# A change to a kernel

A Trainium2 kernel in Tile for eight cores. Each change is traced through the code before it is run; then its result is given, and at the end why.

## The inputs

From the reference program:

~~~python
D_MODEL = 1024
BATCH = 1
SEQ = 1024
DEPTH = 1
MIX_WIDTH = D_MODEL
POOL_WIDTH = MIX_WIDTH // 2
POOL_WINDOWS = (2, 4, 8, 16)
N_POOL_GROUPS = len(POOL_WINDOWS)
POOL_GROUP_DIM = POOL_WIDTH // N_POOL_GROUPS
ATTN_WIDTH = MIX_WIDTH - POOL_WIDTH
HEAD_DIM = 64
N_Q_HEADS = ATTN_WIDTH // HEAD_DIM
N_KV_HEADS = 2
GQA_GROUP = N_Q_HEADS // N_KV_HEADS
WINDOW = 128
BLOCK = 128
N_BUCKETS = 32
MAX_EXACT = N_BUCKETS // 2
MAX_DISTANCE = 128
IN_WIDTH = POOL_WIDTH + N_Q_HEADS * HEAD_DIM + 2 * N_KV_HEADS * HEAD_DIM
D_FF = -(-(8 * D_MODEL) // (3 * 256)) * 256
EPS = 1e-6
NEG_INF = -1e30
kernel_name = "hybrid_pool_swa_sink_t5bias_block"
_drawn_inputs = setup_float32
def setup_float32(seed: int = 0) -> dict:
    key = jax.random.key(0)
    ks = jax.random.split(key, 16)
    f32 = jnp.float32
    def w(k, shape, fan_in):
        return jax.random.normal(k, shape, f32) * (fan_in ** -0.5)
    def gain(k, shape):
        return 1.0 + 0.05 * jax.random.normal(k, shape, f32)
    return {
        "x": jax.random.normal(ks[0], (BATCH, SEQ, D_MODEL), f32),
        "g_pre_mix": gain(ks[1], (DEPTH, D_MODEL)),
        "w_in": w(ks[2], (DEPTH, D_MODEL, IN_WIDTH), D_MODEL),
        "w_pool": w(ks[3], (DEPTH, N_POOL_GROUPS, POOL_GROUP_DIM, POOL_GROUP_DIM), POOL_GROUP_DIM),
        "pool_scale": 1.0 + 0.1 * jax.random.normal(ks[4], (DEPTH, POOL_WIDTH), f32),
        "rel_bias": 0.5 * jax.random.normal(ks[5], (N_BUCKETS, N_Q_HEADS), f32),
        "sinks": 0.5 * jax.random.normal(ks[6], (DEPTH, N_Q_HEADS), f32),
        "w_out": w(ks[7], (DEPTH, MIX_WIDTH, D_MODEL), MIX_WIDTH),
        "g_post_mix": gain(ks[8], (DEPTH, D_MODEL)),
        "g_pre_ffn": gain(ks[9], (DEPTH, D_MODEL)),
        "w_gate": w(ks[10], (DEPTH, D_MODEL, D_FF), D_MODEL),
        "w_up": w(ks[11], (DEPTH, D_MODEL, D_FF), D_MODEL),
        "w_down": w(ks[12], (DEPTH, D_FF, D_MODEL), D_FF),
        "g_post_ffn": gain(ks[13], (DEPTH, D_MODEL)),
    }
def setup_float32(seed=0):
    import zlib
    import numpy as np
    out = dict(_drawn_inputs(seed))
    spreads = {}
    factors = {'sinks': 8.0}
    for name, (base, spread) in spreads.items():
        noise = np.random.default_rng([zlib.crc32(name.encode()), seed]).standard_normal(out[name].shape)
        drawn = base * np.exp(spread * noise) if base else spread * noise
        out[name] = __import__('jax').numpy.asarray(drawn.astype(out[name].dtype))
    for name, factor in factors.items():
        out[name] = (out[name] * factor).astype(out[name].dtype)
    return out
def setup_inputs():
    return {k: jnp.asarray(v).astype(jnp.bfloat16) for k, v in setup_float32(0).items()}
~~~

## The kernel

This version passes the check below.

~~~python
import math
import ml_dtypes
import numpy as np
import concourse.bass as bass
import concourse.tile as tile
from concourse import mybir
from concourse.libnrt import (
    PhysicalAddress,
    get_dma_mask_from_physical,
    logical_to_physical_core_id,
)
BF = mybir.dt.bfloat16
F32 = mybir.dt.float32
ALU = mybir.AluOpType
ACTF = mybir.ActivationFunctionType
ET = mybir.EngineType
NEG = -1e30
EPS = 1e-6
NF = 11
def input_shard_spec():
    return {
        "x": (None, ("core_a", "core_b", "hbm"), None),
        "w_gate": (None, None, "hbm"),
        "w_up": (None, None, "hbm"),
        "w_down": (None, None, "hbm"),
    }
def _bucket_onehot():
    onehot = np.zeros((32, 128), np.float32)
    for n in range(128):
        if n < 16:
            b = n
        else:
            b = min(16 + int(math.log(n / 16.0) / math.log(8.0) * 16.0), 31)
        onehot[b, 127 - n] = 1.0
    return onehot.astype(ml_dtypes.bfloat16)
def _core_table():
    p = np.arange(128)[:, None]
    n = np.arange(128)[None, :]
    t = np.full((8, 128, 2, 128), 0.0, np.float32)
    t[:, :, 0, :] = np.where(n > 127 - p, 0.0, NEG)
    t[:, :, 1, :] = np.where(n <= 127 - p, 0.0, NEG)
    t[0, :, 0, :] = NEG
    return t.astype(ml_dtypes.bfloat16)
def _band_tables():
    cur = np.zeros((8, 128, 4, 128), np.float32)
    prev = np.zeros((8, 32, 4, 128), np.float32)
    n = np.arange(128)
    for r in range(8):
        for s in range(4):
            w = (2, 4, 8, 16)[s]
            cnt = np.minimum(n + 1, w) if r == 0 else np.full(128, w)
            lag = n[None, :] - n[:, None]
            cur[r, :, s, :] = ((lag >= 0) & (lag < w)) / cnt[None, :] - (lag == 0)
            if r:
                prev[r, :, s, :] = ((lag[96:] + 128) < w) / cnt[None, :]
    return cur.astype(ml_dtypes.bfloat16), prev.astype(ml_dtypes.bfloat16)
def kernel(tc, ins, outs):
    nc = tc.nc
    out = outs[0]
    c_onehot = nc.inline_tensor(_bucket_onehot(), name="c_onehot")
    c_core = nc.inline_tensor(_core_table(), name="c_core")
    cur, prev = _band_tables()
    c_band = nc.inline_tensor(cur, name="c_band")
    c_bandp = nc.inline_tensor(prev, name="c_bandp")
    c_id = nc.inline_tensor(
        np.stack([np.eye(128), np.eye(128)[::-1]], 1).astype(ml_dtypes.bfloat16),
        name="c_id",
    )
    d_rb = nc.dram_tensor("d_rb", [256, 8], BF)
    with (
        tc.sbuf_pool(name="sb", bufs=1) as sb,
        tc.sbuf_pool(name="wk", bufs=2) as wk,
        tc.psum_pool(name="pp", bufs=8) as pp,
        tc.manual_schedule(),
    ):
        _kernel(tc, nc, ins, out, sb, wk, pp, c_onehot, c_core, c_band, c_bandp, c_id, d_rb)
def _send(tc, cc, plan, sem, acquire=None, senders=lambda r: range(8) if r == 0 else (), per=1):
    for arm in tc.SwitchCoreId([ET.Pool], n=512):
        rank = arm.logical % 8
        base = arm.logical - rank
        for tgt, o, i, *own in plan(rank):
            phys = logical_to_physical_core_id(base + tgt, arm.node_id_4)
            pa = PhysicalAddress.from_phys(phys)
            mask = get_dma_mask_from_physical(arm.pa.phys, phys)
            cc.remote_dma(o, i, remote_sem=own[0] if own else sem, pid=pa.pnc, routing_id=pa.rid,
                          dma_engine_mask=mask)
        if acquire is not None:
            total = 0
            for r in senders(rank):
                ps = logical_to_physical_core_id(base + r, arm.node_id_4)
                total += per * bin(get_dma_mask_from_physical(ps, arm.pa.phys)).count("1")
            if total:
                cc.wait_inc(sem, total, acquire=acquire if isinstance(acquire, list) else [acquire])
def _kernel(tc, nc, ins, out, sb, wk, pp, c_onehot, c_core, c_band, c_bandp, c_id, d_rb):
    x2d = ins["x"][0]
    win = ins["w_in"][0].rearrange("(c p) n -> p c n", p=128)
    def bank(nm):
        return pp.tile([128, 512], F32, name=nm, tag="ps")
    def after(ins_, on):
        tc.add_manual_dep(
            ins_.ins, on.ins.name,
            mybir.DependencyInfo(mybir.DependencyClass.Sync, mybir.DependencyReason.DATA),
            reason="paced load")
    h2T = sb.tile([128, 2, 8, 128], BF, name="h2T")
    x2o = sb.tile([128, 2, 512], BF, name="x2o")
    rxa = sb.tile([128, 2, NF, 128], BF, name="rxa")
    rxk = sb.tile([128, 3, 128], BF, name="rxk")
    rxu = sb.tile([128, 512], BF, name="rxu")
    rxs = sb.tile([128, 3, 1], F32, name="rxs")
    gat = sb.tile([128, 2, 4, 1024], BF, name="gat")
    ids = sb.tile([128, 2, 128], BF, name="ids")
    xt = sb.tile([128, 1024], BF, name="xt")
    wkv = sb.tile([128, 8, 256], BF, name="wkv")
    wq = sb.tile([128, 8, 512], BF, name="wq")
    wu = sb.tile([128, 8, 512], BF, name="wu")
    wout = sb.tile([128, 8, 1024], BF, name="wout")
    relb = sb.tile([32, 8], BF, name="relb")
    oneh = sb.tile([32, 128], BF, name="oneh")
    gr = sb.tile([8, 128], BF, name="gr")
    gr2 = sb.tile([12, 128], BF, name="gr2")
    snk = sb.tile([128, 8], BF, name="snk")
    cm = sb.tile([128, 2, 128], BF, name="cm")
    wpl = sb.tile([128, 4, 128], BF, name="wpl")
    gpm = sb.tile([128, 1024], BF, name="gpm")
    gpf = sb.tile([128, 512], BF, name="gpf")
    wg = sb.tile([128, 8, 1408], BF, name="wg")
    wup = sb.tile([128, 8, 1408], BF, name="wup")
    wdn = sb.tile([128, 2 * NF, 512], BF, name="wdn")
    wgv = ins["w_gate"][0].rearrange("(c p) n -> p c n", p=128)
    wuv = ins["w_up"][0].rearrange("(c p) n -> p c n", p=128)
    nc.sync.dma_start(out=xt[:], in_=x2d[:, :])
    nc.scalar.dma_start(out=oneh[:], in_=c_onehot[:])
    nc.gpsimd.dma_start(out=relb[:], in_=ins["rel_bias"][:, :])
    nc.sync.dma_start(out=ids[:], in_=c_id[:])
    nc.sync.dma_start(out=wkv[:], in_=win[:, :, 1024:1280])
    nc.sync.dma_start(out=wq[:, 0:4, 0:256], in_=win[:, 0:4, 512:768])
    t_pid = nc.tensor.partition_id()
    t_tp = t_pid % 2
    aoff = [nc.tensor.snap(t_tp * (NF * 128)), nc.tensor.snap(t_tp * (-NF * 128) + NF * 128)]
    nc.gpsimd.dma_start(out=gr[:], in_=ins["g_pre_mix"][0].rearrange("(c p) -> c p", p=128))
    p_pid = nc.gpsimd.partition_id()
    bandc = sb.tile([128, 4, 128], BF, name="bandc")
    bandp = sb.tile([128, 4, 128], BF, name="bandp")
    mhalf = sb.tile([128, 1], F32, name="mhalf")
    nc.vector.memset(mhalf[:], -0.5)
    ident, anti = ids[:, 0, :], ids[:, 1, :]
    warm = sb.tile([128, 1], F32, name="warm")
    nc.scalar.activation(warm[:], mhalf[:], ACTF.Exp)
    rps = bank("rps")
    wz = sb.tile([128, 512], BF, name="wz")
    nc.vector.memset(wz[:], 0.0)
    def warm_pe(n):
        wps = bank("wps")
        for _ in range(n):
            nc.tensor.matmul(wps[:], lhsT=wz[:, 0:128], rhs=wz[:], start=True, stop=True)
    warm_pe(3)
    nc.tensor.matmul(rps[:, 0:8], lhsT=oneh[:], rhs=relb[:], start=True, stop=True)
    rb = sb.tile([128, 8], BF, name="rb")
    xms = sb.tile([128, 2, 1], F32, name="xms")
    xjk = sb.tile([128, 1024], BF, name="xjk")
    nc.scalar.activation(xjk[:, 0:512], xt[:, 0:512], ACTF.Square, scale=1.0 / 32.0, accum_out=xms[:, 0, :])
    nc.vector.scalar_tensor_tensor(xjk[:, 512:1024], xt[:, 512:1024], 1.0 / 1024.0, xt[:, 512:1024],
                                   ALU.mult, ALU.mult, accum_out=xms[:, 1, :])
    nc.vector.tensor_copy(rb[:], rps[:, 0:8])
    last = []
    circ = sb.tile([128, 128, 8], BF, name="circ")
    bias1 = sb.tile([128, 4, 2, 128], BF, name="bias1")
    def load(o, i):
        d = nc.sync.dma_start(out=o, in_=i)
        if len(last) >= 3:
            after(d, last[-3])
        last.append(d)
        return d
    nc.sync.dma_start(out=d_rb[:].rearrange("(j p) h -> p j h", j=2),
                      in_=rb[:].unsqueeze(1).to_broadcast([128, 2, 8]))
    load(wq[:, 4:8, 0:256], win[:, 4:8, 512:768])
    load(wq[:, 0:4, 256:512], win[:, 0:4, 768:1024])
    nc.sync.dma_start(out=circ[:], in_=bass.AP(d_rb[:].tensor, 0, [[8, 128], [1, 1024]]))
    load(wq[:, 4:8, 256:512], win[:, 4:8, 768:1024])
    wo = ins["w_out"][0]
    def loads1(dep):
        after(load(wu[:, :, 0:256], win[:, :, 0:256]), dep)
        load(wu[:, :, 256:512], win[:, :, 256:512])
        wo_load(2)
        wo_load(3)
    def wo_load(j):
        return load(wout[:, 2 * j:2 * j + 2, :], wo[256 * j:256 * j + 256, :].rearrange("(c p) n -> p c n", p=128))
    def loads1b(dep):
        after(wo_load(0), dep)
        wo_load(1)
        return loads2()
    def loads2():
        load(gpm[:], ins["g_post_mix"][:, :].to_broadcast([128, 1024]))
        ffn_cols = [(a, a + 256 if a < 1280 else 1408) for a in range(0, 1408, 256)]
        ffn_pieces = []
        for a, b in ffn_cols:
            ffn_pieces += [(wg[:, :, a:b], wgv[:, :, a:b]), (wup[:, :, a:b], wuv[:, :, a:b])]
        for p in ffn_pieces:
            load(*p)
        pid = nc.sync.partition_id()
        s_tp = pid % 2
        for half in range(2):
            for a in range(0, NF, 4):
                b = min(a + 4, NF)
                r = (s_tp * 1408 if half == 0 else s_tp * -1408 + 1408) + a * 128
                load(wdn[:, half * NF + a:half * NF + b, :],
                     ins["w_down"][0][bass.ds(r, (b - a) * 128), :].rearrange("(c p) n -> p c n", p=128))
        load(gpf[:], ins["g_post_ffn"][:, bass.ds(s_tp * 512, 512)].to_broadcast([128, 512]))
        return pid
    gkf = sb.tile([128, 20], F32, name="gkf")
    nsnk = sb.tile([128, 8], F32, name="nsnk")
    def rstd_of(early, late, nm):
        e = wk.tile([128, 1], F32, name=f"e_{nm}", tag="e_rstd", bufs=4)
        r = wk.tile([128, 1], F32, name=f"r_{nm}", tag="r_rstd", bufs=4)
        nc.gpsimd.tensor_scalar_add(e[:], early, EPS)
        nc.gpsimd.tensor_tensor(e[:], late, e[:], ALU.add)
        nc.gpsimd.tensor_tensor(r[:], e[:], mhalf[:], ALU.pow)
        return r
    def sumsq(ap, n, nm, eng="act"):
        junk = wk.tile([128, n], BF, name=f"j_{nm}", tag=f"junk_{eng}{n}")
        ms = wk.tile([128, 1], F32, name=f"ms_{nm}", tag="ms", bufs=8)
        if eng == "act":
            nc.scalar.activation(junk[:], ap, ACTF.Square, scale=1.0 / 32.0, accum_out=ms[:])
        else:
            nc.vector.scalar_tensor_tensor(junk[:], ap, 1.0 / 1024.0, ap, ALU.mult, ALU.mult,
                                           accum_out=ms[:])
        return ms
    def mkdiag(r, nm):
        diag = wk.tile([128, 128], BF, name=f"dg_{nm}", tag="diag")
        nc.vector.tensor_scalar_mul(diag[:], ident, r[:])
        return diag
    def tp_pe(src, diag, nm, tpb):
        res = [bank(f"tp_{nm}{i}") for i in range(len(tpb))]
        for b, cs in enumerate(tpb):
            for j, c in enumerate(cs):
                nc.tensor.matmul(res[b][:, j * 128:(j + 1) * 128],
                                 lhsT=src[:, c * 128:(c + 1) * 128], rhs=diag[:],
                                 start=True, stop=True)
        return res
    def tp_ev(res, gsel, dst, tpb):
        for b, cs in enumerate(tpb):
            lo, n = cs[0], len(cs)
            if b % 2 == 0:
                nc.vector.tensor_tensor(
                    dst[:, lo:lo + n, :], res[b][:, 0:n * 128].rearrange("p (c n) -> p c n", c=n),
                    gkf[:, 8 * gsel + lo:8 * gsel + lo + n].unsqueeze(2).to_broadcast([128, n, 128]), ALU.mult)
            else:
                for j, c in enumerate(cs):
                    nc.scalar.activation(dst[:, c, :], res[b][:, j * 128:(j + 1) * 128],
                                         ACTF.Copy, scale=gkf[:, 8 * gsel + c:8 * gsel + c + 1])
    TPB = ((0, 1), (2, 3), (4, 5), (6, 7))
    hT = sb.tile([128, 8, 128], BF, name="hT")
    kvo = sb.tile([128, 3, 128], BF, name="kvo")
    qT = sb.tile([128, 4, 128], BF, name="qT")
    uN = sb.tile([128, 512], BF, name="uN")
    mixT = sb.tile([128, 8, 128], BF, name="mixT")
    def proj_q(v, qps, ks):
        for k in ks:
            for j in range(2):
                c = 2 * v + j
                nc.tensor.matmul(qps[:, j * 128:(j + 1) * 128],
                                 lhsT=wq[:, k, c * 128:(c + 1) * 128],
                                 rhs=hT[:, k, :], start=(k == 0 and j == 0), stop=(k == 7 and j == 1))
        if 7 in ks:
            nc.scalar.activation(qT[:, 2 * v:2 * v + 2, :],
                                 qps[:, 0:256].rearrange("p (a n) -> p a n", a=2), ACTF.Copy, scale=0.125)
    def proj_kv():
        kps, vps = bank("kps"), bank("vps")
        for k in range(8):
            nc.tensor.matmul(kps[:, 0:128], lhsT=wkv[:, k, 0:128], rhs=hT[:, k, :],
                             start=(k == 0), stop=(k == 7))
            nc.tensor.matmul(vps[:, 0:128], lhsT=hT[:, k, :], rhs=wkv[:, k, 128:256],
                             start=(k == 0), stop=(k == 7))
        nc.scalar.copy(kvo[:, 0, :], kps[:, 0:128])
        nc.scalar.copy(kvo[64:128, 1, :], kps[0:64, 0:128])
        e = nc.scalar.copy(kvo[0:64, 1, :], kps[64:128, 0:128])
        nc.vector.tensor_copy(kvo[:, 2, :], vps[:, 0:128])
        _send(tc, cc, lambda r: [((r + 1) % 8, rxk[:], kvo[:])], cc.sems[8])
        return e
    def halo_wait(sem, dst):
        _send(tc, cc, lambda r: [], sem, acquire=dst, senders=lambda r: ((r - 1) % 8,))
    def proj_u(ups, j):
        for k in range(8):
            nc.tensor.matmul(ups[:, j * 256:(j + 1) * 256], lhsT=hT[:, k, :],
                             rhs=wu[:, k, j * 256:(j + 1) * 256], start=(k == 0), stop=(k == 7))
    def u_ev(ups, eng):
        e = eng(uN[:], ups[:])
        _send(tc, cc, lambda r: [((r + 1) % 8, rxu[96:128, :], uN[96:128, :])], cc.sems[12])
        return e
    def band_mm():
        bp = bank("bp")
        for s in range(4):
            nc.tensor.matmul(bp[:, s * 128:(s + 1) * 128], lhsT=uN[:, s * 128:(s + 1) * 128],
                             rhs=bandc[:, s, :], start=(s == 0), stop=False)
        for s in range(4):
            nc.tensor.matmul(bp[:, s * 128:(s + 1) * 128], lhsT=rxu[96:128, s * 128:(s + 1) * 128],
                             rhs=bandp[96:128, s, :], start=False, stop=(s == 3))
        dT = wk.tile([128, 4, 128], BF, name="dT", tag="dT")
        nc.vector.tensor_copy(dT[:], bp[:].rearrange("p (s n) -> p s n", s=4))
        return dT
    def sc_args(i):
        kv, par = i // 2, i % 2
        return kv, par, slice(par * 64, (par + 1) * 64), kv ^ par
    def scores_bias(i):
        kv, par, ps, ab = sc_args(i)
        res = bank(f"sps{i}")
        h0 = 4 * kv + par
        rv = res[:].rearrange("p (a k n) -> p a k n", a=2, k=2)
        if kv:
            nc.tensor.matmul(res[:].rearrange("p (a n) -> p a n", a=2), lhsT=anti,
                             rhs=bias1[:, par:par + 3:2, :, :].rearrange("p a k n -> p a (k n)"),
                             start=True, stop=False)
        else:
            nc.tensor.matmul(rv, lhsT=anti, rhs=cm[:].unsqueeze(1).to_broadcast([128, 2, 2, 128]),
                             start=True, stop=False)
            for kb in range(2):
                nc.tensor.matmul(rv[:, :, kb, :], lhsT=anti,
                                 rhs=circ[:, :, h0:h0 + 3:2].rearrange("p n h -> p h n"),
                                 start=False, stop=False)
        return res
    def scores_own(i, res):
        kv, par, ps, ab = sc_args(i)
        for hp in range(2):
            nc.tensor.matmul(res[:, hp * 256 + 128:(hp + 1) * 256], lhsT=qT[ps, 2 * kv + hp, :],
                             rhs=kvo[ps, ab, :], start=False, stop=False)
    def scores_halo(i, res):
        kv, par, ps, ab = sc_args(i)
        for hp in range(2):
            nc.tensor.matmul(res[:, hp * 256:hp * 256 + 128], lhsT=qT[ps, 2 * kv + hp, :],
                             rhs=rxk[ps, ab, :], start=False, stop=(hp == 1))
    nsv = nsnk[:].rearrange("p (v h a) -> p v a h", h=2, a=2)
    class SM:
        pass
    def sm_new():
        o = SM()
        o.P = sb.tile([128, 8, 256], BF, name="P")
        o.m = sb.tile([128, 4, 2], F32, name="m")
        o.nm = sb.tile([128, 4, 2], F32, name="nm")
        o.es = sb.tile([128, 4, 2], F32, name="es")
        o.rs = sb.tile([128, 4, 2], F32, name="rs")
        o.PT = sb.tile([128, 4, 2, 2, 128], BF, name="PT")
        o.S = [None] * 4
        return o
    def sm_max(o, i):
        sl = o.S[i][:].rearrange("p (a n) -> p a n", a=2)
        sk = nsv[:, i // 2, i % 2, :]
        nc.vector.reduce_max(o.m[:, i, :], sl, axis=mybir.AxisListType.X)
        nc.vector.scalar_tensor_tensor(o.nm[:, i, :], o.m[:, i, :], -1.0, sk, ALU.mult, ALU.min)
        nc.gpsimd.tensor_sub(o.es[:, i, :], o.nm[:, i, :], sk)
    def sm_exp(o, i):
        for hp in range(2):
            nc.scalar.activation(o.P[:, 2 * i + hp, :], o.S[i][:, hp * 256:(hp + 1) * 256],
                                 ACTF.Exp, bias=o.nm[:, i, hp:hp + 1],
                                 accum_out=o.rs[:, i, hp:hp + 1])
        if i % 2:
            nc.scalar.activation(o.es[:, i - 1:i + 1, :], o.es[:, i - 1:i + 1, :], ACTF.Exp)
    def sm_fin(o, kv):
        rs = o.rs[:, 2 * kv:2 * kv + 2, :]
        nc.vector.tensor_add(rs, rs, o.es[:, 2 * kv:2 * kv + 2, :])
        nc.vector.reciprocal(rs, rs)
    def attn_pt(o, i, eng):
        pt = pp.tile([128, 2, 2, 128], BF, name=f"ptp{i}", tag="ps")
        for hp in range(2):
            for kb in range(2):
                nc.tensor.transpose(pt[:, kb, hp, :], o.P[:, 2 * i + hp, kb * 128:(kb + 1) * 128], ident)
        eng(o.PT[:, i], pt[:])
    mixN = sb.tile([128, 4, 2, 64], BF, name="mixN")
    def attn_pv(o, kv):
        po = pp.tile([128, 2, 2, 64], F32, name=f"po{kv}", tag="ps")
        for par in range(2):
            for hp in range(2):
                for kb in range(2):
                    nc.tensor.matmul(po[:, hp, par, :], lhsT=o.PT[:, 2 * kv + par, kb, hp, :],
                                     rhs=(rxk, kvo)[kb][:, 2, kv * 64:(kv + 1) * 64],
                                     start=(kb == 0), stop=(kb == 1))
        nc.vector.tensor_tensor(
            mixN[:, 2 * kv:2 * kv + 2, :, :], po[:],
            o.rs[:, 2 * kv:2 * kv + 2, :].rearrange("p a h -> p h a").unsqueeze(3).to_broadcast([128, 2, 2, 64]),
            ALU.mult)
    def mix_tp(kv, eng):
        tp = pp.tile([128, 2, 128], BF, name=f"mt{kv}", tag="ps")
        for c in range(2):
            nc.tensor.transpose(tp[:, c, :], mixN[:, 2 * kv + c, :, :].rearrange("p a n -> p (a n)"), ident)
        eng(mixT[:, 4 + 2 * kv:6 + 2 * kv, :], tp[:])
    def pool_mm(dT):
        mp = bank("mp")
        for s in range(4):
            nc.tensor.matmul(mp[:, s * 128:(s + 1) * 128], lhsT=wpl[:, s, :], rhs=dT[:, s, :],
                             start=True, stop=True)
        nc.vector.tensor_tensor(
            mixT[:, 0:4, :], mp[:].rearrange("p (s n) -> p s n", s=4),
            gkf[:, 16:20].unsqueeze(2).to_broadcast([128, 4, 128]), ALU.mult)
    mss = sb.tile([128, 3, 1], F32, name="mss")
    x2b = sb.tile([128, 1024], BF, name="x2b")
    aT = sb.tile([128, 2 * NF * 128], BF, name="aT")
    def at_of(p):
        return aT[:, p * NF * 128:(p + 1) * NF * 128].rearrange("p (j n) -> p j n", n=128)
    PC = tuple((i * 256, 256) for i in range(4))
    NP = len(PC)
    def outproj(mx, ks, pcs=range(NP)):
        for i in pcs:
            lo, n = PC[i]
            for k in ks:
                nc.tensor.matmul(mx[i][:, 0:n], lhsT=mixT[:, k, :], rhs=wout[:, k, lo:lo + n],
                                 start=(k == 4), stop=(k == 3))
    hs = [slice(0, 512), slice(512, 1024)]
    fgm = sb.tile([128, 1024], F32, name="fgm")
    mjk = sb.tile([128, 3, NP, 256], BF, name="mjk")
    st = sb.tile([128, 3, NP], F32, name="st")
    yv = sb.tile([128, 4], F32, name="yv")
    def mid_sq(mx, h):
        lo, n = PC[h]
        nc.scalar.activation(mjk[:, 0, h, 0:n], mx[h][:, 0:n], ACTF.Square, scale=1.0 / 32.0,
                             accum_out=st[:, 0, h:h + 1])
    def mid_fg(mx, h):
        lo, n = PC[h]
        nc.vector.tensor_tensor(fgm[:, lo:lo + n], mx[h][:, 0:n], gpm[:, lo:lo + n], ALU.mult)
    def mid_a(h):
        lo, n = PC[h]
        nc.scalar.activation(mjk[:, 1, h, 0:n], fgm[:, lo:lo + n], ACTF.Square, scale=1.0 / 32.0,
                             accum_out=st[:, 1, h:h + 1])
    def mid_b(h):
        lo, n = PC[h]
        nc.vector.scalar_tensor_tensor(mjk[:, 2, h, 0:n], fgm[:, lo:lo + n], 1.0 / 512.0, xt[:, lo:lo + n],
                                       ALU.mult, ALU.mult, accum_out=st[:, 2, h:h + 1])
    def mid():
        em = sb.tile([128, 1], F32, name="em")
        r = sb.tile([128, 1], F32, name="r_m")
        nc.gpsimd.tensor_scalar_add(em[:], st[:, 0, 0:1], EPS)
        for i in range(1, NP):
            nc.gpsimd.tensor_tensor(em[:], st[:, 0, i:i + 1], em[:], ALU.add)
        nc.gpsimd.tensor_tensor(r[:], em[:], mhalf[:], ALU.pow)
        u = sb.tile([128, 1], F32, name="u_m")
        nc.vector.reciprocal(u[:], em[:])
        nc.vector.reduce_sum(yv[:, 0:2], st[:, 1:3, :], axis=mybir.AxisListType.X)
        nc.vector.scalar_tensor_tensor(yv[:, 2:3], yv[:, 0:1], u[:], xe[:], ALU.mult, ALU.add)
        t = sb.tile([128, 1024], BF, name="t_m")
        for h in hs:
            nc.scalar.activation(t[:, h], fgm[:, h], ACTF.Copy, scale=r[:])
        nc.vector.scalar_tensor_tensor(yv[:, 3:4], yv[:, 1:2], r[:], yv[:, 2:3], ALU.mult, ALU.add)
        nc.vector.tensor_scalar_max(yv[:, 3:4], yv[:, 3:4], EPS)
        ry = sb.tile([128, 1], F32, name="ry")
        nc.gpsimd.tensor_tensor(ry[:], yv[:, 3:4], mhalf[:], ALU.pow)
        for h in hs:
            nc.vector.tensor_tensor(x2b[:, h], t[:, h], xt[:, h], ALU.add)
        dg = mkdiag(ry, "y")
        return dg
    def mid_tp(dg):
        tp_ev(tp_pe(x2b, dg, "y", TPB), 1, h2T[:, 0, :, :], TPB)
        _send(tc, cc, lambda r: [(r ^ 1, h2T[:, 1, :, :], h2T[:, 0, :, :])], cc.sems[0])
        _send(tc, cc, lambda r: [(t, x2o[:, r % 2, :], x2b[:, (t % 2) * 512:(t % 2) * 512 + 512])
                                 for t in (r ^ 1, r)], cc.sems[1],
              acquire=x2o[:], senders=lambda r: (r, r ^ 1))
        cc.wait_inc(cc.sems[0], 16, acquire=[h2T[:, 1, :, :]])
    def ffn_up(b, lo, hi):
        for f0 in range(lo, hi, 2):
            nf = min(2, NF - f0)
            ps = pp.tile([128, 2, 2, 128], F32, name=f"gu{b}{f0}", tag="ps")
            gj = [(gu, w, j) for gu, w in ((0, wg), (1, wup)) for j in range(nf)]
            kg = [(k, x) for k in range(8) for x in gj] if b == 0 and f0 == 0 else \
                [(k, x) for x in gj for k in range(8)]
            for n, (k, (gu, w, j)) in enumerate(kg):
                nc.tensor.matmul(ps[:, gu, j, :],
                                 lhsT=w[:, k, (f0 + j) * 128:(f0 + j + 1) * 128],
                                 rhs=h2T[:, b, k, :], start=(n == 0), stop=(n == len(kg) - 1))
            sg = wk.tile([128, 2, 128], F32, name=f"sg{b}{f0}", tag="sg", bufs=3)
            nc.scalar.activation(sg[:, 0:nf, :], ps[:, 0, 0:nf, :], ACTF.Silu)
            nc.vector.tensor_tensor(at_of(b)[:, f0:f0 + nf, :], sg[:, 0:nf, :], ps[:, 1, 0:nf, :], ALU.mult)
    def ffn_ship(p, lo, hi):
        sem = cc.sems[2 + 2 * p + (lo > 0)]
        _send(tc, cc, lambda r: [(r ^ 1, rxa[:, (r % 2) ^ p, lo:hi, :], at_of(p)[:, lo:hi, :])], sem)
        cc.wait_inc(sem, 16, acquire=[rxa[:, :, lo:hi, :]])
    def ffn_down(b, fp, lo, hi, c0=0, n=512):
        own = aT[:, bass.ds(aoff[b], NF * 128)]
        for j in range(lo, hi):
            src = own[:, j * 128:(j + 1) * 128] if j < NF else rxa[:, b, j - NF, :]
            nc.tensor.matmul(fp[:, 0:n], lhsT=src, rhs=wdn[:, j, c0:c0 + n],
                             start=(j == 0), stop=(j == 2 * NF - 1))
    outv = out[0].rearrange("(s b p) d -> p b s d", b=2, p=128)
    fgo = [sb.tile([128, 512], F32, name=f"fgo{b}") for b in range(2)]
    def fin_a(b, v, fp, sem, c0=0, n=512):
        junk = wk.tile([128, 512], BF, name=f"j_o{v}", tag="junk_act512")
        nc.scalar.activation(junk[:, 0:n], fp[:, 0:n], ACTF.Square, scale=1.0 / 32.0, accum_out=mss[:, v, :])
        _send(tc, cc, lambda r: [(r ^ 1, rxs[:, v, :], mss[:, v, :])], sem)
        cc.wait_inc(sem, 16, acquire=[rxs[:, v, :]])
        nc.vector.tensor_tensor(fgo[b][:, c0:c0 + n], fp[:, 0:n], gpf[:, c0:c0 + n], ALU.mult)
    def fin_r(b, e, v):
        r = sb.tile([128, 1], F32, name=f"r_o{b}")
        nc.gpsimd.tensor_tensor(e[:], rxs[:, v, :], e[:], ALU.add)
        nc.gpsimd.tensor_tensor(r[:], e[:], mhalf[:], ALU.pow)
        return r
    def fin_stt(b, r, s):
        nc.vector.scalar_tensor_tensor(gat[:, b, 0, s], fgo[b][:, s], r[:], x2o[:, b, s],
                                       ALU.mult, ALU.add)
    def fin_dst(b, rk, s):
        o = (rk % 2) * 512
        return gat[:, b, rk // 2, o + s.start:o + s.stop]
    def fin_first(r, s_pid):
        s = slice(0, 512)
        fin_stt(0, r, s)
        _send(tc, cc, lambda rk: [(0, fin_dst(0, rk, s), gat[:, 0, 0, s])] if rk else [], cc.sems[9],
              acquire=gat[:, 0], senders=lambda rk: range(1, 8) if rk == 0 else ())
        with tc.If(s_pid == 0):
            nc.sync.dma_start(out=outv[:, 0], in_=gat[:, 0, :, :])
    def fin_last(r, s_pid, a_pid):
        halves = slice(0, 256), slice(256, 512)
        for s in halves:
            fin_stt(1, r, s)
        near, far = cc.sems[10], cc.sems[11]
        _send(tc, cc, lambda rk: [(0, fin_dst(1, rk, s), gat[:, 1, 0, s], near if rk < 4 else far)
                                  for s in halves] if rk else [], near)
        with tc.If(s_pid == 0):
            nc.sync.dma_start(out=outv[:, 1, 0, 0:512], in_=gat[:, 1, 0, 0:512])
        _send(tc, cc, lambda rk: [], near, acquire=[gat[:, 1, 0, 512:1024], gat[:, 1, 1, :]], per=2,
              senders=lambda rk: range(1, 4) if rk == 0 else ())
        with tc.If(a_pid == 0):
            nc.scalar.dma_start(out=outv[:, 1, 1, :], in_=gat[:, 1, 1, :])
            nc.scalar.dma_start(out=outv[:, 1, 0, 512:1024], in_=gat[:, 1, 0, 512:1024])
        _send(tc, cc, lambda rk: [], far, acquire=[gat[:, 1, 2, :], gat[:, 1, 3, :]], per=2,
              senders=lambda rk: range(4, 8) if rk == 0 else ())
        with tc.If(s_pid == 0):
            nc.sync.dma_start(out=outv[:, 1, 2, :], in_=gat[:, 1, 2, :])
        with tc.If(a_pid == 0):
            nc.scalar.dma_start(out=outv[:, 1, 3, :], in_=gat[:, 1, 3, :])
    V, A = nc.vector.tensor_copy, nc.scalar.copy
    with tc.collective(
        replica_groups=[list(range(8))],
        shared_outs=[rxk[:], rxu[96:128, :], h2T[:, 1, :, :], x2o[:], rxa[:], rxs[:], gat[:]],
        sems=14,
    ) as cc:
        xe = sb.tile([128, 1], F32, name="xe")
        r1 = sb.tile([128, 1], F32, name="r1")
        nc.gpsimd.tensor_scalar_add(xe[:], xms[:, 1, :], EPS)
        nc.gpsimd.tensor_tensor(xe[:], xms[:, 0, :], xe[:], ALU.add)
        nc.gpsimd.tensor_tensor(r1[:], xe[:], mhalf[:], ALU.pow)
        nc.gpsimd.dma_start(out=snk[:], in_=ins["sinks"][:, :].to_broadcast([128, 8]))
        nc.gpsimd.dma_start(
            out=cm[:], in_=c_core[bass.ds(p_pid, 1)].rearrange("o p s n -> (o p) s n"))
        nc.gpsimd.dma_start(out=gr2[0:8, :], in_=ins["g_pre_ffn"][0].rearrange("(c p) -> c p", p=128))
        nc.gpsimd.dma_start(out=gr2[8:12, :], in_=ins["pool_scale"][0].rearrange("(c p) -> c p", p=128))
        warm_pe(3)
        gps = bank("gps")
        nc.tensor.matmul(gps[:, 0:8], lhsT=gr[:], rhs=ident[0:8, 0:8], start=True, stop=True)
        d1 = mkdiag(r1, "x1")
        nc.vector.tensor_copy(gkf[:, 0:8], gps[:, 0:8])
        t1 = tp_pe(xt, d1, "x1", TPB)
        tp_ev(t1, 0, hT, TPB)
        warm_pe(1)
        sm = sm_new()
        loads1(proj_kv())
        qps = [bank(f"qps{v}") for v in range(2)]
        proj_q(0, qps[0], range(8))
        proj_q(1, qps[1], range(4))
        halo_wait(cc.sems[8], rxk[:])
        nc.gpsimd.dma_start(out=bandc[:], in_=c_band[bass.ds(p_pid, 1)].rearrange("o p s n -> (o p) s n"))
        nc.gpsimd.dma_start(
            out=bandp[96:128, :, :], in_=c_bandp[bass.ds(p_pid, 1)].rearrange("o p s n -> (o p) s n"))
        nc.gpsimd.dma_start(out=wpl[:], in_=ins["w_pool"][0].rearrange("g c d -> c g d"))
        for kb in range(2):
            nc.vector.tensor_tensor(
                bias1[:, :, kb, :], circ[:, :, 4:8].rearrange("p n h -> p h n"),
                cm[:, kb, :].unsqueeze(1).to_broadcast([128, 4, 128]), ALU.add)
        for i in range(2):
            sm.S[i] = scores_bias(i)
            scores_own(i, sm.S[i])
        for i in range(2):
            scores_halo(i, sm.S[i])
        proj_q(1, qps[1], range(4, 8))
        nc.vector.tensor_scalar_mul(nsnk[:], snk[:], -1.0)
        for i in range(2, 4):
            sm.S[i] = scores_bias(i)
        for i in range(2, 4):
            scores_own(i, sm.S[i])
            scores_halo(i, sm.S[i])
        for i in range(4):
            sm_max(sm, i)
            sm_exp(sm, i)
        ups = bank("ups")
        proj_u(ups, 0)
        gps2 = bank("gps2")
        nc.tensor.matmul(gps2[:, 0:12], lhsT=gr2[:], rhs=ident[0:12, 0:12], start=True, stop=True)
        nc.vector.tensor_copy(gkf[:, 8:20], gps2[:, 0:12])
        attn_pt(sm, 0, V)
        sm_fin(sm, 0)
        attn_pt(sm, 1, V)
        proj_u(ups, 1)
        s_pid = loads1b(u_ev(ups, A))
        halo_wait(cc.sems[12], rxu[96:128, :])
        attn_pt(sm, 2, V)
        attn_pv(sm, 0)
        attn_pt(sm, 3, V)
        sm_fin(sm, 1)
        mix_tp(0, A)
        attn_pv(sm, 1)
        mx = [bank(f"mx{i}") for i in range(NP)]
        outproj(mx, (4, 5), (0, 1))
        mix_tp(1, A)
        dT = band_mm()
        outproj(mx, (4, 5), (2, 3))
        nc.scalar.activation(warm[:], mhalf[:], ACTF.Silu)
        outproj(mx, (6, 7), (0,))
        pool_mm(dT)
        outproj(mx, (6, 7), (1, 2, 3))
        outproj(mx, (0, 1), (0, 1, 2))
        for i in range(NP):
            outproj(mx, (2, 3) if i < 3 else (0, 1, 2, 3), (i,))
            mid_sq(mx, i)
            mid_fg(mx, i)
        for i in range(NP):
            mid_a(i)
            mid_b(i)
        warm_pe(14)
        dg = mid()
        mid_tp(dg)
        ffn_up(0, 0, 6)
        ffn_ship(0, 0, 6)
        a_pid = nc.partition_id([ET.SP, ET.Activation])
        ffn_up(1, 0, 6)
        ffn_ship(1, 0, 6)
        ffn_up(0, 6, NF)
        ffn_ship(0, 6, NF)
        ffn_up(1, 6, NF)
        ffn_ship(1, 6, NF)
        fp0 = bank("fp0")
        ffn_down(0, fp0, 0, 22)
        fp1a = bank("fp1a")
        ffn_down(1, fp1a, 0, 22, 0, 384)
        eo = [sb.tile([128, 1], F32, name=f"eo{b}") for b in range(2)]
        fin_a(0, 0, fp0, cc.sems[6])
        nc.gpsimd.tensor_scalar_add(eo[0][:], mss[:, 0, :], EPS)
        fin_first(fin_r(0, eo[0], 0), s_pid)
        fp1b = bank("fp1b")
        ffn_down(1, fp1b, 0, 22, 384, 128)
        fin_a(1, 1, fp1a, cc.sems[7], 0, 384)
        nc.gpsimd.tensor_scalar_add(eo[1][:], mss[:, 1, :], EPS)
        nc.gpsimd.tensor_tensor(eo[1][:], rxs[:, 1, :], eo[1][:], ALU.add)
        fin_a(1, 2, fp1b, cc.sems[13], 384, 128)
        nc.gpsimd.tensor_tensor(eo[1][:], mss[:, 2, :], eo[1][:], ALU.add)
        fin_last(fin_r(1, eo[1], 2), s_pid, a_pid)
~~~

## The check

Each version is built for the chip and then run in the instruction-level simulator with its race detector on. The run must end, and the outputs must be finite and agree with the reference within bounds. A version can fail by a data race, a semaphore race, a deadlock, NaN or inf, wrong values, a read of memory that it has not written, or a refusal by the build. The simulator fills memory that was never written with NaN and refuses most reads of bytes that still belong to an earlier tile. Tile gives a tile its slot at its first write; tiles of one tag take their slots in the order in which the code first writes them, while other ready work may be reordered; a deadlock over slots is found when the kernel is built. The race detector takes semaphore waits and drains, with what follows from them, as order. Queue order serves between TensorE's matmuls and transposes, except in the row-tile case below; on another engine it does not order a compute instruction's write after an earlier compute instruction's read, whatever the distance. It also counts as data races, when nothing orders them, two engines on one PSUM bank and 32-partition quadrant, reads included; two matmuls from different row tiles of one tiling mode into one bank and quadrant; and two Pool instructions in which different Q7 cores both read or both write the same 16 partitions, the cores being counted from each operand's start partition. A wait on an engine's compute instruction covers its earlier compute instructions. Most reads of SBUF or PSUM bytes last written under another tensor's name are refused, padding included.

## Change 1, to the kernel above

~~~diff
--- before.py
+++ after.py
@@ -106,7 +106,7 @@
     rxa = sb.tile([128, 2, NF, 128], BF, name="rxa")
     rxk = sb.tile([128, 3, 128], BF, name="rxk")
     rxu = sb.tile([128, 512], BF, name="rxu")
-    rxs = sb.tile([128, 3, 1], F32, name="rxs")
+    rxs = sb.tile([128, 4, 1], F32, name="rxs")
     gat = sb.tile([128, 2, 4, 1024], BF, name="gat")
     ids = sb.tile([128, 2, 128], BF, name="ids")
     xt = sb.tile([128, 1024], BF, name="xt")
@@ -390,7 +390,7 @@
         nc.vector.tensor_tensor(
             mixT[:, 0:4, :], mp[:].rearrange("p (s n) -> p s n", s=4),
             gkf[:, 16:20].unsqueeze(2).to_broadcast([128, 4, 128]), ALU.mult)
-    mss = sb.tile([128, 3, 1], F32, name="mss")
+    mss = sb.tile([128, 4, 1], F32, name="mss")
     x2b = sb.tile([128, 1024], BF, name="x2b")
     aT = sb.tile([128, 2 * NF * 128], BF, name="aT")
     def at_of(p):
@@ -478,15 +478,21 @@
                              start=(j == 0), stop=(j == 2 * NF - 1))
     outv = out[0].rearrange("(s b p) d -> p b s d", b=2, p=128)
     fgo = [sb.tile([128, 512], F32, name=f"fgo{b}") for b in range(2)]
-    def fin_a(b, v, fp, sem, c0=0, n=512):
+    def fin_sq(b, h, fp, c0, n):
+        v = 2 * b + h
         junk = wk.tile([128, 512], BF, name=f"j_o{v}", tag="junk_act512")
         nc.scalar.activation(junk[:, 0:n], fp[:, 0:n], ACTF.Square, scale=1.0 / 32.0, accum_out=mss[:, v, :])
-        _send(tc, cc, lambda r: [(r ^ 1, rxs[:, v, :], mss[:, v, :])], sem)
-        cc.wait_inc(sem, 16, acquire=[rxs[:, v, :]])
+    def fin_fg(b, fp, c0, n):
         nc.vector.tensor_tensor(fgo[b][:, c0:c0 + n], fp[:, 0:n], gpf[:, c0:c0 + n], ALU.mult)
-    def fin_r(b, e, v):
+    def fin_r(b):
+        v = 2 * b
+        e = sb.tile([128, 1], F32, name=f"eo{b}")
         r = sb.tile([128, 1], F32, name=f"r_o{b}")
-        nc.gpsimd.tensor_tensor(e[:], rxs[:, v, :], e[:], ALU.add)
+        nc.gpsimd.tensor_scalar_add(e[:], mss[:, v, :], EPS)
+        _send(tc, cc, lambda rk: [(rk ^ 1, rxs[:, v:v + 2, :], mss[:, v:v + 2, :])], cc.sems[6 + b])
+        cc.wait_inc(cc.sems[6 + b], 16, acquire=[rxs[:, v:v + 2, :]])
+        nc.gpsimd.tensor_tensor(e[:], mss[:, v + 1, :], e[:], ALU.add)
+        nc.gpsimd.scalar_tensor_tensor(e[:], rxs[:, v, :], rxs[:, v + 1, :], e[:], ALU.add, ALU.add)
         nc.gpsimd.tensor_tensor(r[:], e[:], mhalf[:], ALU.pow)
         return r
     def fin_stt(b, r, s):
@@ -526,7 +532,7 @@
     with tc.collective(
         replica_groups=[list(range(8))],
         shared_outs=[rxk[:], rxu[96:128, :], h2T[:, 1, :, :], x2o[:], rxa[:], rxs[:], gat[:]],
-        sems=14,
+        sems=13,
     ) as cc:
         xe = sb.tile([128, 1], F32, name="xe")
         r1 = sb.tile([128, 1], F32, name="r1")
@@ -621,19 +627,14 @@
         ffn_ship(0, 6, NF)
         ffn_up(1, 6, NF)
         ffn_ship(1, 6, NF)
-        fp0 = bank("fp0")
-        ffn_down(0, fp0, 0, 22)
-        fp1a = bank("fp1a")
-        ffn_down(1, fp1a, 0, 22, 0, 384)
-        eo = [sb.tile([128, 1], F32, name=f"eo{b}") for b in range(2)]
-        fin_a(0, 0, fp0, cc.sems[6])
-        nc.gpsimd.tensor_scalar_add(eo[0][:], mss[:, 0, :], EPS)
-        fin_first(fin_r(0, eo[0], 0), s_pid)
-        fp1b = bank("fp1b")
-        ffn_down(1, fp1b, 0, 22, 384, 128)
-        fin_a(1, 1, fp1a, cc.sems[7], 0, 384)
-        nc.gpsimd.tensor_scalar_add(eo[1][:], mss[:, 1, :], EPS)
-        nc.gpsimd.tensor_tensor(eo[1][:], rxs[:, 1, :], eo[1][:], ALU.add)
-        fin_a(1, 2, fp1b, cc.sems[13], 384, 128)
-        nc.gpsimd.tensor_tensor(eo[1][:], mss[:, 2, :], eo[1][:], ALU.add)
-        fin_last(fin_r(1, eo[1], 2), s_pid, a_pid)
+        def down(b, h, c0, n):
+            fp = bank(f"fp{b}{h}")
+            ffn_down(b, fp, 0, 22, c0, n)
+            fin_sq(b, h, fp, c0, n)
+            fin_fg(b, fp, c0, n)
+        down(0, 0, 0, 384)
+        down(0, 1, 384, 128)
+        fin_first(fin_r(0), s_pid)
+        down(1, 0, 0, 384)
+        down(1, 1, 384, 128)
+        fin_last(fin_r(1), s_pid, a_pid)
~~~

### Trace

1. The diff, hunk by hunk.
 - `rxs` grows from `[128, 3, 1]` to `[128, 4, 1]` F32.
 - `mss` grows the same way.
 - `fin_a` splits into `fin_sq` (Square into `mss[:, v, :]`, `v = 2 * b + h`, tag `junk_act512`) and `fin_fg` (VectorE into `fgo[b]`).
 - `fin_r(b)` now creates `eo{b}`, sends `mss[:, v:v+2, :]`, waits on `cc.sems[6 + b]`, and sums with a new `nc.gpsimd.scalar_tensor_tensor`.
 - `sems=14` becomes `sems=13`.
 - The tail becomes four `down` calls, each with one tile of tag `ps`, with `fin_first` between the second and third.

2. Indices of `mss` and `rxs`. The trips are `down(0,0)` v=0, `down(0,1)` v=1, `down(1,0)` v=2, `down(1,1)` v=3. The extent is 4, so v=3 is in bounds. `fin_r(0)` ships 0:2 and `fin_r(1)` ships 2:4. Each tile holds 16 bytes per partition instead of 12, so growth is negligible. Every slot of `mss` is written once by `accum_out` before it is shipped.

3. Semaphore indices. Does anything still name index 13? `mid_tp` takes 0 and 1. `ffn_ship` takes `2 + 2 * p + (lo > 0)`, which gives 2, 3, 4, 5. `fin_r` takes 6 and 7. `proj_kv` takes 8, `fin_first` 9, `fin_last` 10 and 11, and `u_ev` 12. The largest is 12, so 13 semaphores suffice. The only user of 13 was the removed `fin_a(1, 2, ...)`.

4. Semaphore counts. On core r, `sems[6]` is raised by one remote DMA from core r^1, and the wait is `cc.wait_inc(cc.sems[6 + b], 16, ...)`. The old text sent one `[128, 1]` piece per 16; the new one sends one `[128, 2, 1]` piece per 16. The partition dimension stays 128, and the single transfer accounts for the whole count. `sems[7]` likewise has one sender and one transfer. Could a fast peer's second send fill the first wait? It raises `sems[7]`, not `sems[6]`, so increments for different waits never mix.

5. Remote writes against local reads. The peer may finish `fin_r(0)` and ship slots 2:4 while this core still reads `rxs[:, 0, :]` and `rxs[:, 1, :]`. The written bytes are 8..15 of the tile, the read bytes 0..7. They are disjoint. The acquire list names exactly `rxs[:, v:v+2, :]`, which covers both operands of the new instruction. On the sending side, no later Square writes `mss` slots 0 or 1, so the outgoing DMA has no write to race with.

6. Source of the send. `mss[:, 0:2, :]` is written by two ScalarE instructions, both traced before `fin_r(0)`. The transfer's input names both slots, so the tracked read-after-write covers both. Pool also reads slot v for `tensor_scalar_add` and slot v+1 for `tensor_tensor`, each after its ScalarE producer in the trace. These are reads beside a DMA read, which do not conflict.

7. The `down` matmuls. For `down(0, 0, 0, 384)`, j runs 0..21: j=0 has `start=True`, j=11 is the first to take `rxa[:, 0, 0, :]`, and j=21 has `stop=True`. The output is `fp[:, 0:384]`, 1536 bytes, inside one 2 KiB bank. For `down(0, 1, 384, 128)` a fresh bank is used with columns 384..511 of `wdn`, and `fp[:, 0:128]`. Two groups in two live tiles never share a bank, so the second `start` cannot clear the first group's bits. Batch 1 repeats this.

8. PSUM bank sharing. `fin_sq` reads `fp` on ScalarE and `fin_fg` reads the same bank on VectorE. The Trainium skill's PSUM page states that two engines reading one bank and quadrant together collide. Does anything order them? Tile serialises any same-bank pair of different engines inside one tensor, so VectorE waits for the Square. The four banks come from a tag of eight; their reuse waits for the release of `gu` tiles, whose readers are the Silu and the multiply, both traced already and independent of `fp`. No slot cycle arises.

9. Coverage of `fgo`. `fin_first` runs `fin_stt(0, r, slice(0, 512))`. Before it, `fin_fg` wrote columns 0:384 and 384:512 of `fgo[0]`. `fin_last` reads 0:256 and 256:512 of `fgo[1]`, covered the same way. `gpf` is indexed with the same columns. No column is unwritten.

10. The scratch tag. `junk_act512` has two buffers and is now first written four times instead of three. Each junk tile is written only by ScalarE and never read; the third reuses the first's slot after its release. The later batch's junk does not wait on Pool. That closes with tracked releases.

11. Cross-core progress. Pool on core 0 waits in `fin_first` for seven senders on `sems[9]`. Each of those needs its pair's `sems[6]` transfer, issued before its own wait on `sems[6]`. Both members send first and wait second. TensorE's `down(1, ...)` follows in its own queue and needs nothing from Pool at that point. No cycle forms.

12. The arithmetic. `e` becomes `mss[v] + EPS`, then adds `mss[v+1]`. The last instruction computes `(rxs[v] + rxs[v+1]) + e`. That is all four partial mean squares plus EPS, each scaled by (1/32)^2 = 1/1024 over 384 + 128 columns on each of two cores, 1024 in all. The `pow` with -0.5 gives the intended factor.

13. The new instruction's legality. `nc.gpsimd.scalar_tensor_tensor` takes two `[128, 1]` F32 SBUF tensors, a `[128, 1]` F32 pointer scalar and an in-place `[128, 1]` output. No operand is in PSUM, which Pool cannot reach; dtypes agree and all start at partition 0. The neighbouring Pool writes to `e` are on the same partitions, hence the same cores, and tracked. Whether this opcode is accepted on Pool is a separate question: the kernel issues it elsewhere only as `nc.vector`. The Trainium skill does not say that Pool refuses it, nor that it accepts it. This stays an open build risk that no printed line settles.

14. Tile names. `eo{b}` is now made inside `fin_r`, as `r_o{b}` already is. `eo0` has its last read in the `pow` of `fin_r(0)`, before `eo1` is first written, so even a shared slot would be free.

15. Weighing. Indices, semaphore counts, bank use, coverage and sum all hold. The riskiest new access is the two-slot read of `rxs`, closed by `acquire=[rxs[:, v:v+2, :]]` with its 16 increments from one transfer. The remaining doubt is a build refusal of the new Pool opcode. The forecast is a pass, with that refusal as the likeliest alternative.

Verdict before the run: it passes the check (chance of passing: 72 in 100).

### Result

The version was refused by the build.

~~~text
ValueError: I-7709: Engine Pool is invalid for TensorScalarPtr instruction. Must be DVE. A scalar_tensor_tensor runs only on the Vector engine (DVE), and the compiler refuses the program. Use nc.vector.scalar_tensor_tensor
~~~

## Trying a fix

Step 13 left open this build risk: the message says Pool is invalid for TensorScalarPtr, which is `nc.gpsimd.scalar_tensor_tensor` in `fin_r`, its only use on Pool. The same sum can be written as two Pool `tensor_tensor` adds, a form already accepted beside it; VectorE would also do, with engine crossings.

~~~diff
--- before.py
+++ after.py
@@ -493,5 +493,6 @@
         cc.wait_inc(cc.sems[6 + b], 16, acquire=[rxs[:, v:v + 2, :]])
         nc.gpsimd.tensor_tensor(e[:], mss[:, v + 1, :], e[:], ALU.add)
-        nc.gpsimd.scalar_tensor_tensor(e[:], rxs[:, v, :], rxs[:, v + 1, :], e[:], ALU.add, ALU.add)
+        nc.gpsimd.tensor_tensor(e[:], rxs[:, v, :], e[:], ALU.add)
+        nc.gpsimd.tensor_tensor(e[:], rxs[:, v + 1, :], e[:], ALU.add)
         nc.gpsimd.tensor_tensor(r[:], e[:], mhalf[:], ALU.pow)
         return r
~~~

Both adds repeat the form that the original `fin_r` used, so the opcode refusal goes. Each reads a slot named in `acquire=[rxs[:, v:v+2, :]]`, and the sum still holds four parts plus EPS. No tile, send or semaphore is added. The remaining risk is a fault hidden behind the refusal, in the wider exchange or the reordered tail; the slots and counts there agree, so a pass is likely. Chance of passing: 90 in 100.

The patched version passed the check.

The pass confirms that the opcode was the fault, and it turned up no second fault behind the refusal; the patched version was not run on a chip. The patch cures the fault by spelling the same sum in an accepted opcode. It gives up only the fused form, spending one more Pool instruction; the single exchange in each `fin_r` call stays. The VectorE alternative that the message names was not tried, so it is not proven.

## Why change 1 failed

The deciding rule comes from the build's message: a `scalar_tensor_tensor` runs only on the Vector engine. The engine and opcode pair is refused by itself, so values, semaphores and order play no part. Before the change, `fin_r` added one partial sum at a time on Pool with `tensor_tensor`, and every fused call was written `nc.vector`.

On a chip. The build refuses this version, so no program exists and nothing reaches a chip.

The trace in hindsight. Step 13 reached the deciding line, noted that the kernel issues the opcode elsewhere only as `nc.vector`, and left it an open build risk; step 15 then forecast a pass. That pattern deserved more weight: Pool arithmetic in the passing kernel is limited to `tensor_scalar_add`, `tensor_tensor` and `tensor_sub`. Even `mid`, whose neighbouring additions run on Pool, moves to VectorE for its fused steps. The pattern is evidence and not proof; the message gives the rule.

Step 11 is false where it says that Pool waits in `fin_first`. `cc.wait_inc` by default executes nothing and holds no engine; later accesses of the acquired buffers wait. Its conclusion that no cycle forms was not reached by the refused build, but the patched version ran to the end.

To carry over. When a change gives an engine an opcode that the passing code issues only on another engine, check that pair by itself, apart from operand shapes and memories.
